# A change to a kernel

A Trainium2 kernel in Tile. Each change is traced through the code before it is run; then its result is given, and at the end why.

## The inputs

From the reference program:

~~~python
D_MODEL = 1024
BATCH = 1
SEQ = 1024
DEPTH = 1
GRID_W = 64
CTX_LEN = 256
ATT_HEADS = 16
ATT_KV_HEADS = 4
ATT_HEAD_DIM = 64
ATT_GROUP = ATT_HEADS // ATT_KV_HEADS
WINDOW = 128
ATT_BLOCK = 128
ROPE_BASE = 10000.0
ATT_SCALE = ATT_HEAD_DIM ** -0.5
ML_HEADS = 4
ML_QK_DIM = 128
ML_V_DIM = 256
ML_CHUNK = 128
D_FF = 2816
CONV_W = 3
EPS = 1e-6
NEG_INF = -1e30
ATT_Q_W = ATT_HEADS * ATT_HEAD_DIM
ATT_KV_W = ATT_KV_HEADS * ATT_HEAD_DIM
ML_QK_W = ML_HEADS * ML_QK_DIM
ML_V_W = ML_HEADS * ML_V_DIM
ML_GATE_W = 2 * 2 * ML_HEADS
IN_SPLITS = (ATT_Q_W, ATT_KV_W, ATT_KV_W, ML_QK_W, ML_QK_W, ML_V_W, ML_V_W, ML_GATE_W, D_MODEL, D_MODEL)
IN_W = ATT_Q_W + 2 * ATT_KV_W + 2 * ML_QK_W + 2 * ML_V_W + ML_GATE_W + 2 * D_MODEL
kernel_name = "hybrid_mlstm_swa_dit_layer"
_drawn_inputs = setup_inputs
def setup_inputs(seed: int = 0) -> dict:
    key = jax.random.key(seed)
    ks = jax.random.split(key, 24)
    f32 = jnp.float32
    def nrm(k, shape, scale):
        return jax.random.normal(k, shape, f32) * scale
    gate_offset = jnp.array([0.0, 3.0], f32).reshape(1, 1, 2, 1)
    return {
        "x": nrm(ks[0], (BATCH, SEQ, D_MODEL), 1.0),
        "c": nrm(ks[1], (BATCH, D_MODEL), 1.0),
        "ctx": nrm(ks[2], (BATCH, CTX_LEN, D_MODEL), 1.0),
        "c_ctx": nrm(ks[3], (D_MODEL,), 1.0),
        "w_mod": nrm(ks[4], (DEPTH, D_MODEL, 6 * D_MODEL), 0.5 * D_MODEL ** -0.5),
        "b_mod": nrm(ks[5], (DEPTH, 6 * D_MODEL), 0.02),
        "norm1_w": 1.0 + nrm(ks[6], (DEPTH, D_MODEL), 0.02),
        "w_in": nrm(ks[7], (DEPTH, D_MODEL, IN_W), D_MODEL ** -0.5),
        "q_norm_w": 1.0 + nrm(ks[8], (DEPTH, ATT_HEAD_DIM), 0.02),
        "k_norm_w": 1.0 + nrm(ks[9], (DEPTH, ATT_HEAD_DIM), 0.02),
        "attn_sink": nrm(ks[10], (DEPTH, ATT_HEADS), 0.5),
        "ml_gate_b": gate_offset + nrm(ks[11], (DEPTH, 2, 2, ML_HEADS), 0.3),
        "ml_norm_w": 1.0 + nrm(ks[12], (DEPTH, ML_V_W), 0.02),
        "w_branch_att": nrm(ks[13], (DEPTH, ATT_Q_W, D_MODEL), ATT_Q_W ** -0.5),
        "w_branch_ml": nrm(ks[14], (DEPTH, ML_V_W, D_MODEL), ML_V_W ** -0.5),
        "w_out": nrm(ks[15], (DEPTH, D_MODEL, D_MODEL), D_MODEL ** -0.5),
        "norm2_w": 1.0 + nrm(ks[16], (DEPTH, D_MODEL), 0.02),
        "w_up": nrm(ks[17], (DEPTH, D_MODEL, 2 * D_FF), D_MODEL ** -0.5),
        "conv_w": nrm(ks[18], (DEPTH, CONV_W, 2 * D_FF), CONV_W ** -0.5),
        "conv_b": nrm(ks[19], (DEPTH, 2 * D_FF), 0.02),
        "w_down": nrm(ks[20], (DEPTH, D_FF, D_MODEL), D_FF ** -0.5),
    }
def setup_inputs(seed=0):
    import zlib
    import numpy as np
    out = dict(_drawn_inputs(seed))
    spreads = {}
    factors = {'ctx': 4.151,
     'b_mod': 2.872,
     'norm1_w': 8.0,
     'q_norm_w': 8.0,
     'k_norm_w': 8.0,
     'attn_sink': 8.0,
     'ml_norm_w': 33.067,
     'norm2_w': 8.0,
     'conv_b': 8.0}
    for name, (base, spread) in spreads.items():
        noise = np.random.default_rng([zlib.crc32(name.encode()), seed]).standard_normal(out[name].shape)
        drawn = base * np.exp(spread * noise) if base else spread * noise
        out[name] = jnp.asarray(drawn.astype(out[name].dtype))
    for name, factor in factors.items():
        out[name] = (out[name] * factor).astype(out[name].dtype)
    return out
~~~

## The kernel

This version passes the check below. Parts that the changes do not touch are left out, as marked.

~~~python
import math
from contextlib import ExitStack
import concourse.bass as bass
import concourse.tile as tile
from concourse import mybir
from concourse._compat import with_exitstack
F32 = mybir.dt.float32
F32R = mybir.dt.float32r
AF = mybir.ActivationFunctionType
ALU = mybir.AluOpType
AX = mybir.AxisListType
PSUM = bass.MemoryType.PSUM
DRAM = bass.MemoryType.DRAM
P = 128
D = 1024
L = 1024
NCTX = 256
NT = NCTX + L
KT = D // P
NB = L // P
NCB = NCTX // P
NBLK = NT // P
HD = 64
NKV = 4
GRP = 4
MLH = 4
DQK = 128
DV = 256
DVA = 258
DFF = 2816
NFC = DFF // P
EPS = 1e-6
NEG = -1e30
class Ctx:
    pass
def copy_act(nc, out, in_, scale=1.0):
    return nc.scalar.activation(out, in_, AF.Copy, scale=scale)
def split_from(nc, hi, lo, src, eng="v"):
    h = copy_act(nc, hi, src)
    (nc.vector if eng == "v" else nc.gpsimd).tensor_tensor(lo, src, hi.bitcast(F32), op=ALU.subtract)
    return h
class Weights:
    def __init__(self, nc, tc, ctx, width, bufs, raw_bufs, name):
        self.nc = nc
        self.W = width
        self.name = name
        self.n = 0
        self.rp = ctx.enter_context(tc.tile_pool(name=f"{name}_raw", bufs=raw_bufs, reuse_waits="tile"))
        self.hp = ctx.enter_context(tc.tile_pool(name=f"{name}_h", bufs=bufs, reuse_waits="tile"))
        self.lp = ctx.enter_context(tc.tile_pool(name=f"{name}_l", bufs=bufs, reuse_waits="tile"))
    def pair(self, src, n, block=None):
# ... lines 52 to 54 left out
        if block is None:
            raw = self.rp.tile([P, 2, self.W], F32, tag="raw", name=f"{self.name}r{i}")[:, :, :n]
# ... lines 57 to 59 left out
        h = self.hp.tile([P, 2, self.W], F32R, tag="h", name=f"{self.name}h{i}")[:, :, :n]
        lo = self.lp.tile([P, 2, self.W], F32R, tag="l", name=f"{self.name}l{i}")[:, :, :n]
        split_from(nc, h, lo, raw)
        return h, lo
    def load(self, src, n, block=None):
        out = []
        for k2 in range(KT // 2):
            h, lo = self.pair(src[:, 2 * k2 : 2 * k2 + 2, :], n, block)
            for j in range(2):
                out.append((h[:, j], lo[:, j]))
        return out
def mm3(nc, ps, lhs, rhs, ls, rs, start=True, stop=True):
    n = len(lhs)
    for i in range(n):
        lh, ll = lhs[i]
        rh, rl = rhs[i]
        nc.tensor.matmul(ps, lh[:, ls], rh[:, rs], start=start and i == 0, stop=False)
        nc.tensor.matmul(ps, lh[:, ls], rl[:, rs], start=False, stop=False)
        nc.tensor.matmul(ps, ll[:, ls], rh[:, rs], start=False, stop=stop and i == n - 1)
def sl(a, n):
    return slice(a, a + n)
@with_exitstack
def layer_kernel(ctx: ExitStack, tc: tile.TileContext, A: dict, out: bass.AP, dbg=None):
    nc = tc.nc
    dbg = dbg or {}
    cp = ctx.enter_context(tc.tile_pool(name="cp", bufs=1, reuse_waits="tile"))
    dr = ctx.enter_context(tc.tile_pool(name="dr", bufs=1, space=DRAM, reuse_waits="tile"))
    ident = cp.tile([P, P], F32, name="ident")
    nc.sync.dma_start(ident, A["ident"])
    expo = cp.tile([P, 16], F32, name="expo")
    nc.gpsimd.memset(expo, -0.5)
    attT_d = dr.tile([D, L], F32, name="attT_d")
    mlT_d = dr.tile([D, L], F32, name="mlT_d")
    sga_d = dr.tile([D, L], F32, name="sga_d")
    sgm_d = dr.tile([D, L], F32, name="sgm_d")
    vecT = cp.tile([P, 256], F32, name="vecT")
    V_C, V_N1, V_N2, V_BM, V_CB, V_CW = 0, 16, 24, 32, 80, 124
    mods = cp.tile([P, 4, KT], F32, name="mods")
    m2 = cp.tile([P, 3, KT], F32, name="m2")
    g_d = [dr.tile([1, D], F32, name=f"g{i}_d") for i in range(2)]
    sil = cp.tile([P, KT, 2], F32, name="sil")
    psx = ExitStack()
    ps1 = psx.enter_context(tc.tile_pool(name="ps_mm", bufs=2, space=PSUM, reuse_waits="tile"))
    pst = psx.enter_context(tc.tile_pool(name="ps_tp", bufs=3, space=PSUM, reuse_waits="tile"))
    psx_s = ExitStack()
    pss = psx_s.enter_context(tc.tile_pool(name="ps_s", bufs=1, space=PSUM, reuse_waits="tile"))
    ph1 = ExitStack()
    hp = ph1.enter_context(tc.tile_pool(name="hTp", bufs=1, reuse_waits="tile"))
    hH = [hp.tile([P, L], F32R, name=f"hH{k}") for k in range(KT)]
    hL = [hp.tile([P, L], F32R, name=f"hL{k}") for k in range(KT)]
    hT = list(zip(hH, hL))
    gtile = hp.tile([P, NBLK, 16], F32, name="gtile")
    gb = hp.tile([P, 16], F32, name="gb")
    def mm_tile(name):
        return ps1.tile([P, 512], F32, tag="mm", name=name)
    def fl_tile(name):
        return ps1.tile([P, 512], F32, tag="fl", name=name, bufs=1)
    def tp_tile(name):
        return pst.tile([P, 512], F32, tag="tp", name=name)
    def s_tile(name):
        return pss.tile([P, 1024], F32, tag="s", name=name)
    kx_d = dr.tile([NCB, P, MLH * DQK], F32, name="kx_d")
    vx_d = dr.tile([NCB, P, MLH * DV], F32, name="vx_d")
    E = Ctx()
# ... lines 124 to 158 left out
def dump(nc, tc, src, dst):
    with tc.tile_pool(name="dump", bufs=2, reuse_waits="tile") as dp:
        for i in range(src.shape[0] // P):
            t = dp.tile([P, src.shape[1]], F32, tag="d", name=f"dump{i}")
            nc.sync.dma_start(t, src[i * P : (i + 1) * P])
            nc.sync.dma_start(dst[i * P : (i + 1) * P], t)
def mod_product(E, pool, n):
    nc, (i, k) = E.nc, divmod(n, KT)
    q, o = i // 2, i % 2 * 4
    if k == 0:
        E.macc = pool.tile([P, 512], F32, tag="macc", name=f"macc{i}", bufs=1)
        E.maccs[i] = E.macc
    w = pool.tile([P, 512], F32, tag="wmod", name=f"wmb{n}", bufs=1)
# ... lines 172 to 178 left out
def mod_row(E, pool, i, bank=None, row=None):
# ... lines 180 to 187 left out
    if i in (1, 7):
        pg = E.tp_tile(f"gT{q}") if bank is None else bank[:, P:]
        nc.tensor.transpose(pg[:KT, :P], E.m2[:, 0], E.ident)
        row = (pool.tile([P, 512], F32, tag="wmod", name=f"grow{q}", bufs=1) if row is None else row)[:KT, :P]
        nc.vector.tensor_copy(row, pg[:KT, :P])
        nc.sync.dma_start(E.g_d[q // 3].rearrange("o (k c) -> (o k) c", c=P), row)
def attention_setup(E, st):
    nc, tc, A = E.nc, E.tc, E.A
    ap = st.enter_context(tc.tile_pool(name="at1", bufs=1, reuse_waits="tile"))
    at = Ctx()
    maskA = ap.tile([P, 640], F32, name="maskA")
    mask7 = ap.tile([P, 512], F32, name="mask7")
    nsink = ap.tile([P, 16], F32, name="nsink")
    sink = ap.tile([P, 16], F32, name="sink")
    qw = ap.tile([P, 2, HD], F32, name="qw")
    TA = [ap.tile([P, NB, HD], F32, name=f"TA{i}") for i in range(2)]
    TB = [ap.tile([P, NB, HD], F32, name=f"TB{i}") for i in range(2)]
    def constants():
        nc.sync.dma_start(qw[:, 0], A["q_norm_w"].to_broadcast([P, HD]))
        nc.sync.dma_start(qw[:, 1], A["k_norm_w"].to_broadcast([P, HD]))
# ... lines 208 to 222 left out
    KcA = ap.tile([P, NKV, NCTX], F32R, name="KcA")
    KcB = ap.tile([P, NKV, NCTX], F32R, name="KcB")
    Vc = ap.tile([P, NCB, NKV, P], F32R, name="Vc")
    at.__dict__.update(maskA=maskA, mask7=mask7, nsink=nsink, sink=sink, qw=qw, TA=TA, TB=TB, KcA=KcA, KcB=KcB, Vc=Vc, constants=constants, tables=tables)
    return at
def stage_startup(E, at):
    nc, tc, A, ident, expo, vecT, mods = E.nc, E.tc, E.A, E.ident, E.expo, E.vecT, E.mods
    mm_tile, tp_tile, s_tile, wts = E.mm_tile, E.tp_tile, E.s_tile, E.wts
    H = KT // 2
    with ExitStack() as st:
        sp = st.enter_context(tc.tile_pool(name="st1", bufs=1, reuse_waits="tile"))
        wp = st.enter_context(tc.tile_pool(name="stw", bufs=2, reuse_waits="tile"))
        xp = st.enter_context(tc.tile_pool(name="stx", bufs=11, reuse_waits="tile"))
        def block(name):
            return xp.tile([P, D], F32, tag="x", name=name)
        rows = sp.tile([P, 2, P], F32, name="vrows")
# ... lines 239 to 247 left out
        ss = sp.tile([P, NBLK], F32, name="ss")
        rs = sp.tile([P, NBLK], F32, name="rs")
        def load(i):
            t = block(f"x{i}")
            src = A["ctx"][i * P : (i + 1) * P] if i < NCB else A["x"][(i - NCB) * P : (i - NCB + 1) * P]
            nc.sync.dma_start(t, src)
            return t
        def norm(i, t):
            junk = wp.tile([P, D], F32, tag="junk", name=f"xj{i}", bufs=1)
            nc.scalar.activation(junk, t, AF.Square, accum_out=ss[:, i : i + 1])
            nc.gpsimd.tensor_scalar(ss[:, i : i + 1], ss[:, i : i + 1], 1.0 / D, EPS, op0=ALU.mult, op1=ALU.add)
            nc.gpsimd.tensor_tensor(rs[:, i : i + 1], ss[:, i : i + 1], expo[:, 0:1], op=ALU.pow)
            nc.vector.tensor_scalar(t, t, rs[:, i : i + 1], None, op0=ALU.mult)
# ... lines 261 to 263 left out
        def modulation(i):
            mrow = sp.tile([P, 1024], F32, name=f"mrow{i}", tag="mrow")[:2]
# ... lines 266 to 276 left out
        def modulated(c, k, hi, lo, src, nm):
            w = hi.shape[1]
            f = sp.tile([P, 512], F32, tag="hf", name=f"hf{nm}", bufs=3)[:, :w]
            nc.scalar.activation(f, src, AF.Identity, bias=mods[:, 2 + c, k : k + 1], scale=mods[:, c, k : k + 1])
            split_from(nc, hi, lo, f)
        hc = [[sp.tile([P, NCTX], F32R, name=f"hc{x}{k}") for x in "HL"] for k in range(KT)]
        xc = []
        def turn_context(k2):
            pt = tp_tile(f"xct{k2}")
            for j in range(2):
                for c in range(NCB):
                    k = 2 * k2 + j
                    nc.tensor.transpose(
                        pt[:, (2 * j + c) * P : (2 * j + c + 1) * P], xc[c][:, k * P : (k + 1) * P], ident
                    )
            return pt
        def context(k2, pt):
            for j in range(2):
                k = 2 * k2 + j
                modulated(1, k, *hc[k], pt[:, j * NCTX : (j + 1) * NCTX], f"c{k}")
        for i in range(2):
            for k in range(KT):
                w = block(f"wm{i}_{k}")
                nc.sync.dma_start(w, A["w_modA"][i][:, k])
                for n in range(2):
                    nc.tensor.matmul(
                        pm[i][n], sil[:, k], w[:, n * 512 : (n + 1) * 512], start=k == 0, stop=k == KT - 1
                    )
                if i == 0 and k in (3, 4):
                    xc.append(load(k - 3))
            if i == 0:
# ... lines 308 to 318 left out
        def k_stack(kf, nh, name):
            w = nh * HD
            kk = wp.tile([P, 512], F32, tag="kk", name=f"kk{name}", bufs=1)
            kh = kk[:, : 2 * w].rearrange("p (h r d) -> p h r d", r=2, d=HD)
            kv = kf.rearrange("p (h d) -> p h d", d=HD)
            for r in range(2):
                copy_act(nc, kh[:, :, r].bitcast(F32R), kv)
            kl = wp.tile([P, 512], F32, tag="kl", name=f"kl{name}", bufs=1)
            kl4 = kl[:, : 2 * w].rearrange("p (h r d) -> p h r d", r=2, d=HD)
            for r in range(2):
                nc.vector.tensor_tensor(kl4[:, :, r].bitcast(F32R), kv, kh[:, :, r], op=ALU.subtract)
            return kk, kl
        def both(ps, w, n, ks):
            for k in ks:
                for c in range(NCB):
                    mm3(nc, ps[c][:, :n], hc[k : k + 2], w[k : k + 2], sl(c * P, P), sl(0, n), k == 0, k == KT - 2)
        X = {}
        def latent(t, k):
            pt = tp_tile(f"xt{t}_{k}")
            for c in range(4):
                nc.tensor.transpose(pt[:, c * P : (c + 1) * P], X[4 * t + c][:, k * P : (k + 1) * P], ident)
            hi, lo = E.hT[k]
            ts = sl(t * 512, 512)
            modulated(0, k, hi[:, ts], lo[:, ts], pt, f"{t}_{k}")
        pieces = [(t, k) for t in range(2) for k in range(KT)]
        def latents(n):
            for _ in range(min(n, len(pieces))):
                t, k = pieces.pop(0)
                if k == 0:
                    for c in range(4):
                        norm(NCB + 4 * t + c, X[4 * t + c])
                latent(t, k)
# ... lines 351 to 362 left out
        def context_keys():
            for c in range(NCB):
                ps = pkc[c]
                sq = wp.tile([P, 256], F32, tag="sq", name=f"sqc{c}", bufs=1)
                nc.scalar.activation(sq, ps[:, :256], AF.Square)
                rstd = wp.tile([P, 4], F32, tag="ssc", name=f"ssc{c}", bufs=2)
# ... lines 369 to 371 left out
                kf = wp.tile([P, 256], F32, tag="qf", name=f"kcf{c}", bufs=2)
# ... lines 373 to 383 left out
        cs = sp.tile([P, NB, HD], F32, name="cs")
        for i in range(4):
# ... lines 386 to 391 left out
            for k in range(0, KT, 2):
# ... lines 393 to 395 left out
                latents(1)
                if i == 1 and k < 4:
                    for c in range(2 * k, 2 * k + 4, 2):
                        X[4 + c // 2] = load(NCB + 4 + c // 2)
# ... lines 400 to 403 left out
            for c in range(NCB):
                ps = pcx[c]
                kvx = wp.tile([P, 388], F32, tag="kvx", name=f"kvx{i}_{c}", bufs=3)
# ... lines 407 to 416 left out
def stage_attention(E, st, at):
# ... lines 418 to 421 left out
    kp = st.enter_context(tc.tile_pool(name="atk", bufs=2, reuse_waits="tile"))
    wp = st.enter_context(tc.tile_pool(name="atw", bufs=2, reuse_waits="tile"))
    pp = st.enter_context(tc.tile_pool(name="atp", bufs=4, reuse_waits="tile"))
    fp = st.enter_context(tc.tile_pool(name="atf", bufs=2, reuse_waits="tile"))
    dp = st.enter_context(tc.tile_pool(name="atm", bufs=1, reuse_waits="tile"))
    G = {}
    S1, S2, S3, S4 = {}, {}, {}, {}
    def proj(g, b):
        if b == 0:
            G[g] = dict(
                w=wts.load(A["w_att0"] if g == 0 else A["w_att"][g - 1], 400 if g == 0 else 384),
                KA=kp.tile([P, L], F32R, tag="KA", name=f"KA{g}"),
                KB=kp.tile([P, L], F32R, tag="KB", name=f"KB{g}"),
                V=kp.tile([P, NB, P], F32R, tag="V", name=f"V{g}"),
# ... lines 436 to 442 left out
        V = G[g]["V"]
        copy_act(nc, V[:, b, 0:HD], ps[:, 320:384])
        nc.vector.tensor_tensor(V[:, b, HD:P], ps[:, 320:384], V[:, b, 0:HD].bitcast(F32), op=ALU.subtract)
        sq = wp.tile([P, 320], F32, tag="sq", name=f"sq{n}", bufs=1)
        nc.scalar.activation(sq, ps[:, :320], AF.Square)
        ss = wp.tile([P, 8], F32, tag="ss", name=f"ss{n}", bufs=6)
# ... lines 449 to 452 left out
        qf = wp.tile([P, 320], F32, tag="qf", name=f"qf{n}", bufs=2)
        t2 = wp.tile([P, 320], F32, tag="t2", name=f"t2{n}", bufs=2)
# ... lines 455 to 459 left out
            def tb(T, a, z):
                return T[:, b, None, a:z].to_broadcast([P, nh, z - a])
# ... lines 462 to 466 left out
    def stacks(g, b):
        n = f"{g}_{b}"
        qf, ss = S1.pop((g, b))
        kf = wp.tile([P, 2, HD], F32, tag="kf", name=f"kf{n}", bufs=2)
# ... lines 471 to 475 left out
        QT = wp.tile([P, 512], F32R, tag="QT", name=f"QT{n}", bufs=3)
# ... lines 477 to 487 left out
    def scores(g, b):
# ... lines 489 to 492 left out
        W = nl + NCTX
        off = 512 - nl
        mask = maskA[:, 128:640] if b == 0 else (mask7 if b == NB - 1 else maskA)
        KA, KB = G[g]["KA"], G[g]["KB"]
        st4 = wp.tile([P, 16], F32, tag="st", name=f"st{n}", bufs=4)
        Ps = []
        for h in range(4):
# ... lines 500 to 505 left out
            pm = pp.tile([P, 640], F32, tag="P", name=f"P{n}_{h}", bufs=8)
# ... lines 507 to 522 left out
    def pv(g, b):
# ... lines 524 to 528 left out
        def values(kb):
            ph, plo = parts[kb]
            v = G[g]["V"][:, b0 + kb] if kb < b1 - b0 else Vc[:, kb - (b1 - b0), g]
            nc.tensor.matmul(po, v, ph, start=kb == 0, stop=False)
            nc.tensor.matmul(po, v, plo, start=False, stop=kb == nk - 1)
        for kb in range(nk):
# ... lines 535 to 537 left out
            ph = pp.tile([P, 512], F32R, tag="ph", name=f"ph{n}_{kb}", bufs=3)
            plo = pp.tile([P, 512], F32R, tag="pl", name=f"pl{n}_{kb}", bufs=3)
# ... lines 540 to 545 left out
        o2 = wp.tile([HD, 512], F32, tag="o2", name=f"o2{n}", bufs=1)
# ... lines 547 to 552 left out
    FW = {}
    def filler(n):
        c, t = n // 2, n % 2
        if t == 0:
            fh = fp.tile([P, KT, P], F32R, tag="fh", name=f"fh{c}")
            fl = fp.tile([P, KT, P], F32R, tag="fl", name=f"fl{c}")
            for i in range(2):
                raw = wts.rp.tile([P, 2, 400], F32, tag="raw", name=f"fr{c}_{i}").rearrange("p a b -> p (a b)")
# ... lines 561 to 566 left out
        o = fp.tile([P, 512], F32, tag="fo", name=f"fo{c}_{t}", bufs=1)
# ... lines 568 to 570 left out
    SKIPS = (6, 12, 18)
    seq = [(g, b) for g in range(NKV) for b in range(NB)]
    N = len(seq)
    for n in range(N + 5):
# ... lines 575 to 580 left out
        if 0 <= n - 4 < N:
            pv(*seq[n - 4])
        if n not in SKIPS and n < N + len(SKIPS):
            filler(n - sum(s < n for s in SKIPS))
        if n < N:
            for i in range(3 * n // 2, 3 * (n + 1) // 2):
                mod_product(E, dp, i)
def stage_mlstm(E, st):
    nc, tc, A, ident, expo, hT, wts, dr = E.nc, E.tc, E.A, E.ident, E.expo, E.hT, E.wts, E.dr
    mm_tile, tp_tile, s_tile, mlT_d, gtile = E.mm_tile, E.tp_tile, E.s_tile, E.mlT_d, E.gtile
    E.psx_s.close()
    psd = E.psx_s.enter_context(tc.tile_pool(name="ps_d", bufs=2, space=PSUM, reuse_waits="tile"))
    E.d_tile = lambda name: psd.tile([P, 512], F32, tag="d", name=name)
    mp = st.enter_context(tc.tile_pool(name="ml1", bufs=1, reuse_waits="tile"))
    kp = st.enter_context(tc.tile_pool(name="mlk", bufs=13, reuse_waits="tile"))
    vp = st.enter_context(tc.tile_pool(name="mlv", bufs=13, reuse_waits="tile"))
    mlw = mp.tile([P, 2 * MLH], F32, name="mlw")
    nc.sync.dma_start(mlw, A["ml_norm_w"])
    mlmask = mp.tile([P, 2, P], F32, name="mlmask")
    nc.sync.dma_start(mlmask, A["mlmask"])
    ones2 = mp.tile([P, 4], F32, name="ones2")
    nc.gpsimd.memset(ones2, 0.0)
    nc.gpsimd.memset(ones2[:, 0:1], 1.0)
    zz = mp.tile([P, P], F32, name="zz")
    nc.gpsimd.memset(zz, 0.0)
    ones = mp.tile([P, P], F32, name="onesm")
    nc.gpsimd.memset(ones, 1.0)
    def b512(name):
        return bp.tile([P, 512], F32R, tag="b512", name=name)
    H = {}
    def orders(h):
        f = list(range(NBLK))
        bk = [1, 0] + list(range(NBLK - 1, NCB - 1, -1))
        return [(0, f), (1, bk)] if h % 2 == 0 else [(1, bk), (0, f)]
    def v_tiles(h, j, src):
        vh = vp.tile([P, DVA], F32R, tag="VH", name=f"VH{h}_{j}")
        vl = vp.tile([P, DVA], F32R, tag="VL", name=f"VL{h}_{j}")
        nc.gpsimd.tensor_copy(vh[:, DV:DVA], ones2[:, 0:2])
        nc.gpsimd.tensor_copy(vl[:, DV:DVA], ones2[:, 2:4])
        split_from(nc, vh[:, 0:DV], vl[:, 0:DV], src)
        return vh, vl
    def proj_kv(h):
        w = wts.load(A["w_ml"][h], 384)
        ks, vs = [None] * NBLK, [None] * NBLK
        for j in orders(h)[0][1]:
            k = kp.tile([P, DQK], F32, tag="k", name=f"k{h}_{j}")
            if j < NCB:
                nc.sync.dma_start(k, E.kx_d[j][:, h * DQK : (h + 1) * DQK])
                vr = kp.tile([P, DV], F32, tag="vr", name=f"vr{h}_{j}", bufs=2)
                nc.sync.dma_start(vr, E.vx_d[j][:, h * DV : (h + 1) * DV])
                vs[j] = v_tiles(h, j, vr)
            else:
                ps = mm_tile(f"kv{h}_{j}")
                mm3(nc, ps[:, :384], hT, w, sl((j - NCB) * P, P), sl(0, 384))
                copy_act(nc, k, ps[:, 0:DQK], scale=DQK ** -0.5)
                vs[j] = v_tiles(h, j, ps[:, 128:384])
            ks[j] = k
            if h == 0 and j - NCB in (0, 3, 6):
                branch_sums()
        H.setdefault(h, {}).update(k=ks, V=vs)
    def proj_q(h):
        w = wts.load(A["w_mlqo"][h], 384)
        H.setdefault(h, {})["wqo"] = w
        qT = []
        for t in range(2):
            ps = mm_tile(f"q{h}_{t}")
            mm3(nc, ps, w, hT, sl(0, DQK), sl(t * 512, 512))
            qh, ql = b512(f"qh{h}_{t}"), b512(f"ql{h}_{t}")
            split_from(nc, qh, ql, ps)
            qT.append((qh, ql))
        H[h]["qT"] = qT
    def trans_k(h):
        kT = []
        for t in range(2):
            pt = tp_tile(f"kT{h}_{t}")
            for c in range(4):
                nc.tensor.transpose(pt[:, c * P : (c + 1) * P], H[h]["k"][NCB + 4 * t + c], ident)
            kh, kl = b512(f"kh{h}_{t}"), b512(f"kl{h}_{t}")
            split_from(nc, kh, kl, pt)
            kT.append((kh, kl))
        H[h]["kT"] = kT
    def proj_o(h):
        w = H[h]["wqo"]
        sgs = [rp.tile([P, 4, DV], F32, tag="sg", name=f"sg{h}_{t}", bufs=2) for t in range(2)]
        for cc in range(NB) if h % 2 else range(NB - 1, -1, -1):
            ps = mm_tile(f"mo{h}_{cc}")
            mm3(nc, ps[:, :DV], hT, w, sl(cc * P, P), sl(DQK, DV))
            fn = AF.Sigmoid if h == MLH - 1 else AF.Copy
            nc.scalar.activation(sgs[cc // 4][:, cc % 4], ps[:, :DV], fn)
        H[h]["sg"] = sgs
    GC = {}
    def gate_math():
        with ExitStack() as s2:
            gp = s2.enter_context(tc.tile_pool(name="gt", bufs=1, reuse_waits="tile"))
            def t128(name):
                return gp.tile([P, P], F32, name=name)
            lf = gp.tile([P, NBLK, 8], F32, name="lf")
            gv = gtile.rearrange("p j (d f h) -> p j d f h", d=2, f=2)
            fin = gp.tile([P, NBLK, 8], F32, name="fin")
            nc.vector.tensor_copy(fin.rearrange("p j (d h) -> p j d h", d=2), gv[:, :, :, 1])
            e = gp.tile([P, NBLK, 8], F32, name="ge")
            nc.scalar.activation(e, fin, AF.Abs)
            nc.scalar.activation(e, e, AF.Exp, scale=-1.0)
            u1 = gp.tile([P, NBLK, 8], F32, name="gu")
            nc.vector.tensor_scalar(u1, e, 1.0, None, op0=ALU.add)
            nc.scalar.activation(lf, u1, AF.Ln)
            r1 = gp.tile([P, NBLK, 8], F32, name="gr")
            nc.vector.tensor_scalar(r1, u1, -1.0, None, op0=ALU.add)
# ... lines 689 to 696 left out
            def place(dst, src_of):
                d4 = dst.rearrange("p (d x) -> p d x", d=2)
                f3 = d4[:, 0, 0:40].rearrange("p (h j) -> p h j", h=4)
                b3 = d4[:, 1, 0:40].rearrange("p (h j) -> p h j", h=4)
                nc.vector.tensor_copy(f3, src_of(0, 0, NBLK))
                nc.vector.tensor_copy(b3[:, :, 1::-1], src_of(1, 0, NCB))
                nc.vector.tensor_copy(b3[:, :, NBLK - 1 : NCB - 1 : -1], src_of(1, NCB, NBLK))
# ... lines 704 to 706 left out
            def to_rows(src, name):
                pt = tp_tile(f"gT{name}")
                nc.tensor.transpose(pt[:, :P], src, ident)
                o = t128(name)
                nc.vector.tensor_copy(o[0:64], pt[0:64, :P])
                nc.vector.tensor_copy(o[64:128], pt[64:128, P - 1 :: -1] if False else pt[64:128, 0:P][:, ::-1])
                return o
# ... lines 714 to 722 left out
            row = gp.tile([1, 3 * P], F32, name="grow_s")
            nc.vector.tensor_copy(row[:, 0 : 2 * P], pr[0:1, 0 : 2 * P])
            mrow = gp.tile([1, P], F32, name="gmrow")
            nc.vector.memset(mrow, 0.0)
            sc = gp.tile([1, 16], F32, name="gsc")
# ... lines 728 to 737 left out
            mprev = gp.tile([P, 1], F32, name="gmp")
# ... lines 739 to 753 left out
            dec = mp.tile([P, P], F32, name="dec")
            nc.vector.tensor_copy(dec, pd[:, :P])
            def nat(src, name):
                o = t128(name)
                nc.vector.tensor_copy(o[0:64], src[0:64])
                nc.vector.tensor_copy(o[64:128], src[64:128, ::-1])
                return o
            un = nat(u, "gun")
            u_d = dr.tile([P, P], F32, name="u_d")
# ... lines 763 to 768 left out
            call = mp.tile([P, 512], F32, name="gcall")
            nc.vector.tensor_copy(call, pcs)
            GC.update(u_d=u_d, dec=dec, col=lambda nm, r: call[:, cols[nm] + r : cols[nm] + r + 1])
    def rowidx(d, h, c):
        if d == 0:
            j = c
        else:
            j = (NCB - 1 - c) if c < NCB else NCB + (NBLK - 1 - c)
        return d * 64 + h * NBLK + j
    DM = {}
    def decays(h):
        for i in range(2):
            for d, _ in orders(h):
                t = i ^ d
                u = DM[h, t, d] = wp.tile([P, 4, P], F32, tag="ub", name=f"ub{h}_{t}_{d}", bufs=4)
# ... lines 784 to 792 left out
    EARLY = 2
    def states(h):
        col, ks, VA = GC["col"], H[h]["k"], H[h]["V"]
        Cs = [None, None]
        CHL = [{}, {}]
        def update(d, i, c):
            r = rowidx(d, h, c)
            nm = f"{h}_{d}_{i}"
            kh = wp.tile([P, DQK], F32R, tag="kwh", name=f"kwh{nm}", bufs=3)
            kl = wp.tile([P, DQK], F32R, tag="kwl", name=f"kwl{nm}", bufs=3)
            wk = col("wK", r)
            E.kw = nc.gpsimd.tensor_scalar(kh, ks[c], wk, 1.0, op0=ALU.mult, op1=ALU.mult)
            nc.vector.scalar_tensor_tensor(kl, ks[c], wk, kh.bitcast(F32), op0=ALU.mult, op1=ALU.subtract)
            pd = psd.tile([P, 512], F32, tag="d", name=f"dC{nm}")
            mm3(nc, pd[:, :DVA], [(kh, kl)], [VA[c]], sl(0, P), sl(0, DVA))
            if i == 0:
                Cs[d] = wp.tile([P, DVA], F32, tag=f"C{d}", name=f"C{nm}", bufs=1)
                nc.vector.tensor_copy(Cs[d], pd[:, :DVA])
            else:
                nc.vector.scalar_tensor_tensor(
                    Cs[d], Cs[d], GC["dec"][:, r : r + 1], pd[:, :DVA], op0=ALU.mult, op1=ALU.add
                )
            if i >= NCB - 1:
                ch = wp.tile([P, DVA], F32R, tag=f"CH{d}", name=f"CH{nm}", bufs=3)
                cl = wp.tile([P, DVA], F32R, tag=f"CL{d}", name=f"CL{nm}", bufs=3)
                split_from(nc, ch, cl, Cs[d])
                CHL[d][i + 1] = (ch, cl)
# ... lines 820 to 823 left out
    def core(h):
# ... lines 825 to 828 left out
        SD = [[None, None], [None, None]]
# ... lines 830 to 840 left out
        hf = rp.tile([P, NB, DV], F32, tag="hf", name=f"hf{h}", bufs=1)
        def output(d, i, c, first):
# ... lines 843 to 850 left out
            num = wp.tile([P, 260], F32, tag="num", name=f"nm{nm}", bufs=3)
# ... lines 852 to 873 left out
    def halves(h):
        return (1, 0) if h % 2 == 0 else (0, 1)
    def readout(h):
        hf, sgs = H[h]["hf"], H[h]["sg"]
        for t in halves(h):
            if h < MLH - 1:
                nc.scalar.activation(sgs[t], sgs[t], AF.Sigmoid)
            rr = rp.tile([P, 8], F32, tag="rr", name=f"rr{h}_{t}", bufs=2)
            for c in range(4):
                junk = rp.tile([P, 512], F32, tag="mo", name=f"rj{h}_{t}_{c}", bufs=2)
# ... lines 884 to 889 left out
    def turn(h):
        hf = H[h]["hf"]
        for t in halves(h):
            for v in range(2):
                pt = tp_tile(f"mt{h}_{t}_{v}")
                for c in range(4):
                    nc.tensor.transpose(pt[:, c * P : (c + 1) * P], hf[:, 4 * t + c, v * P : (v + 1) * P], ident)
                o = rp.tile([P, 512], F32, tag="mo", name=f"mo{h}_{t}_{v}", bufs=2)
                nc.scalar.activation(o, pt, AF.Copy, scale=mlw[:, 2 * h + v : 2 * h + v + 1])
                nc.sync.dma_start(mlT_d[h * DV + v * P : h * DV + (v + 1) * P, t * 512 : (t + 1) * 512], o)
    E.sums_d = {n: dr.tile([P, 4, KT // 2, 512], F32, name=f"{n}_d") for n in ("s_ba", "t_at", "s_bm")}
    SUMS = [(n, i) for n in ("s_ba", "t_at", "s_bm") for i in range(KT // 2)]
    def branch_sums():
        n, i = SUMS.pop(0)
        two = [rp.tile([P, 4, DV], F32, tag="sg", name=f"{n}{i}_{j}", bufs=2) for j in range(2)]
        x, y, z, w = [t.rearrange("p c d -> p (c d)")[:, o : o + 512] for t in two for o in (0, 512)]
        tt = nc.vector.tensor_tensor
        if n[0] == "s":
            wb = A["w" + n[1:]]
            for o, src in ((x, wb[0, :, i]), (y, wb[1, :, i]), (z, wb[1, :, i + 4]), (w, wb[0, :, i + 4])):
                nc.scalar.dma_start(o, src)
            tt(z, y, z, op=ALU.add)
            tt(y, x, y, op=ALU.subtract)
            tt(x, z, x, op=ALU.subtract)
            tt(w, w, x, op=ALU.subtract)
            res = z, x, y, w
        else:
            for o, r, t in ((x, i, 0), (y, i, 1), (w, i + 4, 0), (z, i + 4, 1)):
                nc.scalar.dma_start(o, E.attT_d[r * P : (r + 1) * P, t * 512 : (t + 1) * 512])
            tt(x, y, x, op=ALU.subtract)
            tt(y, z, y, op=ALU.subtract)
            tt(z, z, x, op=ALU.subtract)
            tt(w, w, z, op=ALU.subtract)
            res = x, z, y, w
        for j, o in enumerate(res):
            nc.sync.dma_start(E.sums_d[n][:, j, i], o)
    gate_math()
    bp = st.enter_context(tc.tile_pool(name="mlb", bufs=15, reuse_waits="tile"))
    wp = st.enter_context(tc.tile_pool(name="mlw", bufs=2, reuse_waits="tile"))
    rp = st.enter_context(tc.tile_pool(name="mlr", bufs=2, reuse_waits="tile"))
    proj_kv(0)
    trans_k(0)
    states(0)
    proj_q(0)
    decays(0)
    for h in range(MLH):
        core(h)
        if h + 1 < MLH:
            decays(h + 1)
        proj_o(h)
        readout(h)
        if h + 1 < MLH:
            proj_kv(h + 1)
            states(h + 1)
        turn(h)
        if h + 1 < MLH:
            proj_q(h + 1)
            trans_k(h + 1)
            for _ in range((3, 3, 3)[h]):
                branch_sums()
def stage_tail(E, st):
    nc, tc, A, ident, expo, vecT, dr, out, dbg = E.nc, E.tc, E.A, E.ident, E.expo, E.vecT, E.dr, E.out, E.dbg
    attT_d, mlT_d, sga_d, sgm_d = E.attT_d, E.mlT_d, E.sga_d, E.sgm_d
    mm_tile, tp_tile, s_tile = E.mm_tile, E.tp_tile, E.s_tile
    V_N2, V_BM, V_CB, V_CW = 24, 32, 80, 124
    tp1 = st.enter_context(tc.tile_pool(name="tl1", bufs=1, reuse_waits="tile"))
    sX, sA = ExitStack(), ExitStack()
    left = lambda name, bufs: sX.enter_context(tc.tile_pool(name=name, bufs=bufs, reuse_waits="tile"))
    xts = [left(f"xt{i}", 8) for i in range(6)]
    rawp, op4p, op2p = left("ffr", 2), left("ffo", 10), left("ffq", 4)
    xts.append(left("xt6", 8))
    nx = [0]
    def op4(name, dt=F32R):
        return op4p.tile([P, 1024], dt, tag="o4", name=name)
    def op2(name, dt=F32R):
        return op2p.tile([P, 512], dt, tag="o2", name=name)
    def load_raw(src, nm, ks=range(2)):
        raws = {}
        for k4 in ks:
            raws[k4] = raw = rawp.tile([P, 4, 512], F32, tag="raw", name=f"{nm}r{k4}")
            for k2 in range(2):
                E.lastw = nc.sync.dma_start(raw[:, 2 * k2 : 2 * k2 + 2], src[:, 4 * k4 + 2 * k2 : 4 * k4 + 2 * k2 + 2, :])
        return raws
    def load_w(src, nm, gate=None, ks=range(2), raws=None):
        out = []
        for k4 in ks:
            raw = (raws or load_raw(src, nm, [k4]))[k4]
            for k2 in range(2):
                if gate is not None:
                    two = raw[:, 2 * k2 : 2 * k2 + 2]
                    nc.vector.tensor_tensor(two, two, gate[:, None, :].to_broadcast([P, 2, 512]), op=ALU.mult)
                h, lo = op4(f"{nm}h{k4}_{k2}"), op4(f"{nm}l{k4}_{k2}")
                E.wh = split_from(nc, h, lo, raw[:, 2 * k2 : 2 * k2 + 2].rearrange("p k c -> p (k c)"))
                for j in range(2):
                    out.append((h[:, j * 512 : (j + 1) * 512], lo[:, j * 512 : (j + 1) * 512]))
        return out
    xm_d = dr.tile([L, D], F32, name="xm_d")
    y1_d = dr.tile([D, L], F32, name="y1_d")
    sM = ExitStack()
    mp = sM.enter_context(tc.tile_pool(name="tlm", bufs=1, reuse_waits="tile"))
    gp = sM.enter_context(tc.tile_pool(name="tlg", bufs=1, reuse_waits="tile"))
    def x512(name, dt=F32R, pool=None):
        if pool is None:
            pool = nx[0] % 56 // 8
            nx[0] += 1
        return xts[pool].tile([P, 512], dt, tag="x", name=name)
    g1b = tp1.tile([P, D], F32, name="g1b")
    g2b = tp1.tile([P, D], F32, name="g2b")
    m2 = E.m2[:, 1:3]
    tiles = [(n, t, c) for n in range(2) for t in range(2) for c in range(4)]
    def place(n, t, c):
        r0 = n * 512 + c * P
        return slice(r0, r0 + P), slice(t * 512, (t + 1) * 512)
    def ahead(pool, src, tag, nm, bufs, order):
        got, todo = {}, list(order)
        def take(*which):
            while todo and (which not in got or len(got) < bufs - 4):
                j = todo.pop(0)
                got[j] = pool.tile([P, 512], F32, tag=tag, name=f"{nm}{j[0]}{j[1]}{j[2]}", bufs=bufs)
                rs, ts = place(*j)
                nc.scalar.dma_start(got[j], src[rs, ts])
            return got.pop(which, None)
        return take
    t0, t1 = slice(0, 512), slice(512, 1024)
    tt = nc.vector.tensor_tensor
    def factors(src, wb, T, S):
        rows = lambda k, t: lambda k0: src[(k + k0) * P : (k + k0 + 2) * P, t].rearrange("(k p) t -> p k t", p=P)
        cols8 = lambda n, k: lambda k0: wb[n][:, k + k0 : k + k0 + 2]
        sums = lambda s, i: lambda k0: s[:, i, k0 : k0 + 2]
        return [
            (rows(0, t0), cols8(0, 0)), (rows(4, t0), cols8(0, 4)), (sums(T, 1), sums(S, 1)), (sums(T, 0), sums(S, 0)),
            (sums(T, 2), sums(S, 2)), (rows(4, t1), sums(S, 3)), (sums(T, 3), cols8(1, 4)),
        ]
    sd = E.sums_d
    FACT = {
# ... lines 1025 to 1027 left out
    HOME = {"a": (6, 0, 2, 5) * 3 + (6, 0), "m": (3, 5, 2) * 4 + (5, None)}
    ML, SPLIT = {}, {}
    def ml_sums(i):
        if i == 0:
            for m in (0, 1):
                ML[m] = rawp.tile([P, 4, 512], F32, tag="raw", name=f"tm{m}")
# ... lines 1034 to 1043 left out
    def operand(nm, i, x):
        p, k0 = i // 2, i % 2 * 2
        if nm == "m" and x == "a" and p in (2, 3, 4, 6):
            raw = ML[{2: 1, 3: 0, 4: 2, 6: 3}[p]][k0 : k0 + 2]
        else:
            if nm == "a" and x == "w" and i < 2:
                raw = rawp.tile([P, 2, 512], F32, tag="raw", name=f"b{nm}{x}r{i}")
# ... lines 1051 to 1060 left out
    def operands(nm, i):
        return list(zip(operand(nm, i, "a"), operand(nm, i, "w")))
# ... lines 1063 to 1070 left out
    def branch(nm, sg_d, pool):
        nonlocal y1
        u2, m1 = [[x512(f"b{nm}{u}{c}", F32, pool) for c in range(4)] for u in "um"]
        got, before = {}, y1
        def fetch(j):
            for q in quarters[4 * j : 4 * j + 4]:
                rs, ts = place(*q)
                got[q] = [gp.tile([P, 512], F32, tag="sg", name=f"sg{nm}{q[0]}{q[1]}{q[2]}", bufs=8), None]
                nc.scalar.dma_start(got[q][0], sg_d[rs, ts])
                if nm == "m" and j == 0:
                    fetch1(q)
        def fetch1(q):
            rs, ts = place(*q)
            got[q][1] = mp.tile([P, 512], F32, tag="y1", name=f"y1{q[0]}{q[1]}{q[2]}", bufs=4)
            nc.scalar.dma_start(got[q][1], y1_d[rs, ts])
        def gated(q, c, src, dst=None):
# ... lines 1087 to 1101 left out
            with ExitStack() as pin:
                if 0 and (nm, i) in SPLIT:
                    pin.enter_context(tc.issue_after(SPLIT[nm, i].ins))
                split_from(nc, yh, yl, sg)
            yT[q[1]][q[0] * 4 + c] = (yh, yl)
        X, Y = sets if nm == "a" else sets[::-1]
        for p in range(7):
            ps = (X, Y)[p % 2]
            for i in (2 * p, 2 * p + 1):
                if queue:
                    ready.append(operands(*queue.pop(0)))
                if i in FETCH[nm]:
                    fetch(FETCH[nm].index(i))
                if nm == "m" and i == 7:
                    for c in range(4):
                        fetch1((1, 1, c))
                if nm == "a" and i in SUMS_AT:
                    ml_sums(SUMS_AT.index(i))
                for j, (a, w) in enumerate(ready.pop(0)):
                    k = i % 2 * 2 + j
                    for c in range(4):
                        cs = sl(c * P, P)
                        product(nc, ps[c], [(w[0][:, cs], w[1][:, cs])], [a], p in (0, 1, 3) and k == 0, k == 3)
            for c in range(4):
                if p == 0:
# ... lines 1127 to 1143 left out
    SUMS_AT = (4, 6, 8, 10)
    FETCH = dict(a=(0, 4, 6, 12), m=(0, 4, 9, 12))
# ... lines 1146 to 1149 left out
    def norm_factors():
        nc.vector.scalar_tensor_tensor(m2[:, 1], m2[:, 1], 1.0, vecT[:, V_N2 : V_N2 + KT], op0=ALU.add, op1=ALU.mult)
        nc.vector.tensor_scalar(m2[:, 1], m2[:, 1], float(D) ** 0.5, None, op0=ALU.mult)
    sM.close()
    accp = sA.enter_context(tc.tile_pool(name="accp", bufs=8, side="right", reuse_waits="tile"))
    acc = [None] * NB
    for b in (4, 5, 6, 7, 0, 1, 2, 3):
        acc[b] = accp.tile([P, D], F32, tag="a", name=f"acc{b}")
        nc.sync.dma_start(acc[b], A["x"][b * P : (b + 1) * P])
    xj = tp1.tile([P, 640], F32, name="xj")[:, :512]
    def project(n, b, w):
        ps = mm_tile(f"op{n}_{b}")
        mm3(nc, ps, yT[b // 4], w, sl((b % 4) * P, P), sl(0, 512))
        half = acc[b][:, n * 512 : (n + 1) * 512]
        if n == 0:
            o = op2(f"og{b}", F32)
            E.og = nc.vector.tensor_tensor(o, ps, g1b[:, 0:512], op=ALU.mult)
            nc.vector.tensor_tensor(half, o, half, op=ALU.add)
        else:
            nc.vector.tensor_tensor(half, ps, half, op=ALU.add)
            nc.sync.dma_start(xm_d[b * P : (b + 1) * P], acc[b])
    RS = {}
    def square(b, n=1):
        if n == 0:
            RS[b] = tp1.tile([P, 4], F32, name=f"rrx{b}")
        rr = RS[b]
        sq = nc.scalar.activation(xj, acc[b][:, n * 512 : (n + 1) * 512], AF.Square, accum_out=rr[:, n : n + 1])
        if n == 0:
            return sq
        nc.gpsimd.tensor_scalar(rr[:, 2:3], rr[:, 0:1], rr[:, 1:2], D * EPS, op0=ALU.add, op1=ALU.add)
        nc.gpsimd.tensor_tensor(rr[:, 3:4], rr[:, 2:3], expo[:, 0:1], op=ALU.pow)
    def scale(b, dst=None):
        nc.vector.tensor_scalar(acc[b] if dst is None else dst, acc[b], RS[b][:, 3:4], None, op0=ALU.mult)
    H = KT // 2
    B = {}
    homes = dict(b11=5, b21=6, t2=4, t1=0, b22=1, t3=2, t4=3)
    def put(m, k, src, s=slice(0, 512)):
        if B.setdefault(m, [None] * H)[k] is None:
            B[m][k] = [x512(f"{m}{x}{k}", pool=homes[m]) for x in "hl"]
        split_from(nc, *[o[:, s] for o in B[m][k]], src)
    def affine(f, pt, k):
        nc.scalar.activation(f, pt, AF.Identity, bias=m2[:, 0, k : k + 1], scale=m2[:, 1, k : k + 1])
    def raw0(k):
        return acc[k // 2][:, (k % 2) * 512 : (k % 2 + 1) * 512]
    def first_half(k0):
        for k in range(k0, k0 + H):
            pt = tp_tile(f"x2t{k}")
            for c in range(4):
                nc.tensor.transpose(pt[:, c * P : (c + 1) * P], xs[c][k // 4][:, (k % 4) * P : (k % 4 + 1) * P], ident)
            affine(raw0(k), pt, k)
            put("b11" if k < H else "b21", k % H, raw0(k))
# ... lines 1201 to 1218 left out
    def t3(g, k):
        f = RAW[g][k]
        sub(f[:, cols[0]], f[:, cols[1]], f[:, cols[0]])
    def put_t1(g):
        for k in range(H):
            put("t1", k, raw0(k)[:, cols[g]], cols[g])
    NK = NFC // 2
    T = dr.tile([P, 4, NK, 512], F32, name="wt_d")
    E.w_early = 3
    def weight_sums(k, a0, a1, b0, b1, eng=None):
        for w, i, o in ((a0, 0, k), (a1, 1, k), (b0, 0, NK + k), (b1, 1, NK + k)):
            (eng or nc.sync).dma_start(w, A["w_dn"][i, :, o])
        sub(a0, a1, a0)
        sub(a1, b1, a1)
        sub(b1, b1, a0)
        sub(b0, b0, b1)
        for i, o in enumerate((a0, b1, a1, b0)):
            nc.sync.dma_start(T[:, i, k], o)
    psc = E.psx_s
    U = Units(
        nc, lambda j: A["w_up"][j], lambda n: rawp.tile([P, KT, 256], F32, tag="raw", name=n), op4, op2,
        lambda tag, n: dict(A=mm_tile, F=E.fl_tile, B=tp_tile, C=lambda n: E.c_tile(n))[tag](n),
        lambda tag, n: accp.tile([P, L], F32, tag="a", name=n), B,
# ... lines 1242 to 1257 left out
    psc = st.enter_context(tc.tile_pool(name="ps_c", bufs=2, space=PSUM, reuse_waits="tile"))
    E.c_tile = lambda n: psc.tile([P, 512], F32, tag="C", name=n)
# ... lines 1260 to 1310 left out
def product(nc, ps, lhs, rhs, start, stop=True):
    n = len(lhs)
    for i in range(n):
        (lh, ll), (rh, rl) = lhs[i], rhs[i]
        nc.tensor.matmul(ps, lh, rh, start=start and i == 0, stop=False, skip_group_check=True)
        nc.tensor.matmul(ps, lh, rl, start=False, stop=False, skip_group_check=True)
        nc.tensor.matmul(ps, ll, rh, start=False, stop=stop and i == n - 1, skip_group_check=True)
class Units:
    def __init__(self, nc, src, raw, op4, op2, bank, out, B):
        self.nc, self.src, self.raw, self.op4, self.op2, self.bank, self.out, self.B = nc, src, raw, op4, op2, bank, out, B
        self.raws, self.R1, self.mid, self.S, self.Q = {}, {}, {}, {}, {}
    @staticmethod
    def v(t):
        return t.rearrange("p (k c) -> p k c", c=P)
    @staticmethod
    def op(pair, o):
        return pair[o : o + 4]
    def pair(self, j, nm, new, src):
        p = self.v(new(f"{nm}h{j}")), self.v(new(f"{nm}l{j}"))
        split_from(self.nc, *p, src)
        return [(p[0][:, k], p[1][:, k]) for k in range(p[0].shape[1])]
    def lead(self, j):
        self.raws[j] = raw = self.raw(f"ur{j}")
        self.nc.sync.dma_start(raw, self.src(j))
        if j != 2:
            self.R1[j] = self.pair(j, "r1", self.op4, raw[:, :, 0:P])
    def lead_first(self, j):
        raw = self.v(self.op4(f"uf{j}", F32))
        self.nc.sync.dma_start(raw, self.src(j)[:, :, 0:P])
        self.R1[j] = self.pair(j, "r1", self.op4, raw)
    def first_mm(self, j):
        nc, B, r1 = self.nc, self.B, self.R1.pop(j)
        pa, pc = self.bank("F" if j == 2 else "A", f"pa{j}"), self.bank("C", f"pc{j}")
        product(nc, pa, self.op(r1, 0), B["b11"], True)
        product(nc, pc, self.op(r1, 4), B["b21"], True)
        self.mid[j] = pa, pc
    def first_ev(self, j):
        nc = self.nc
        pa, pc = self.mid[j]
        ua = self.out("u", f"ua{j}")
        copy_act(nc, ua[:, 0:512], pa)
        nc.vector.tensor_tensor(ua[:, 0:512], pc, ua[:, 0:512], op=ALU.add)
        self.mid[j] = pa, ua
    def first(self, j):
        self.first_mm(j)
        self.first_ev(j)
    def prep(self, j):
        raw, t = self.raws[j], self.nc.vector.tensor_tensor
        a11, a21, a22 = raw[:, 0:4, 0:P], raw[:, 0:4, P:256], raw[:, 4:8, P:256]
        s12 = self.v(self.op4(f"s12_{j}", F32))
        t(s12[:, 0:4], a21, a22, op=ALU.add)
        t(s12[:, 4:8], s12[:, 0:4], a11, op=ALU.subtract)
        self.S[j] = s12
        self.Q[j] = [self.pair(j, "q1", self.op4, s12)]
    def prep2(self, j):
        raw, t = self.raws.pop(j), self.nc.vector.tensor_tensor
        a11, a12, a21, a22 = raw[:, 0:4, 0:P], raw[:, 4:8, 0:P], raw[:, 0:4, P:256], raw[:, 4:8, P:256]
        s34 = self.v(self.op4(f"s34_{j}", F32))
        t(s34[:, 0:4], a11, a21, op=ALU.subtract)
        t(s34[:, 4:8], a12, self.S.pop(j)[:, 4:8], op=ALU.subtract)
        self.Q[j] += [self.pair(j, "q2", self.op4, s34), self.pair(j, "r2", self.op2, a22)]
    def prep_apart(self, j, new):
        raw, t = self.raws[j], self.nc.vector.tensor_tensor
        a11, a12, a21, a22 = raw[:, 0:4, 0:P], raw[:, 4:8, 0:P], raw[:, 0:4, P:256], raw[:, 4:8, P:256]
        s1, s2, s3, s4 = [self.v(new(f"s{i}_{j}", F32)) for i in range(1, 5)]
        t(s1, a21, a22, op=ALU.add)
        t(s2, s1, a11, op=ALU.subtract)
        t(s4, a12, s2, op=ALU.subtract)
        t(s3, a11, a21, op=ALU.subtract)
        self.Q[j] = [sum([self.pair(j, f"q1{i}", new, s) for i, s in enumerate((s1, s2))], [])]
        self.S[j] = s3, s4
    def prep2_apart(self, j):
        h, lo = [self.v(self.op4(f"q2{x}{j}")) for x in "hl"]
        for i, s in enumerate(self.S.pop(j)):
            split_from(self.nc, h[:, 4 * i : 4 * i + 4], lo[:, 4 * i : 4 * i + 4], s)
        r2 = self.pair(j, "r2", self.op2, self.raws.pop(j)[:, 4:8, P:256])
        self.Q[j] += [[(h[:, k], lo[:, k]) for k in range(8)], r2]
# ... lines 1388 to 1409 left out
def stage_ffn(E, st):
    nc, tc, A, vecT, dr, out = E.nc, E.tc, E.A, E.vecT, E.dr, E.out
    xm_d, g2b, U, ur = E.xm_d, E.g2b, E.U, E.accp
    V_CB, V_CW = 80, 124
    sA, sX = E.sA, E.sX
    NK, H = NFC // 2, slice(0, 512)
    f_d = dr.tile([DFF, L], F32, name="f_d")
    s1_d, s2_d = [dr.tile([NK * P, L], F32, name=f"{n}_d") for n in ("fs1", "fs2")]
    T, weight_sums = E.T, E.weight_sums
    rawp, op4, op2 = E.rawp, E.op4, E.op2
    def conv_gate(j, ua, ug):
        res = []
        for u, ch in ((ua, j), (ug, NFC + j)):
            r = ur.tile([P, L], F32, tag="a", name=f"cv{j}_{ch}")
            def cw(i):
                return vecT[:, V_CW + 44 * i + ch : V_CW + 44 * i + ch + 1]
# ... lines 1426 to 1436 left out
    def hidden_sums(k, fb):
        fa, o = [ur.tile([P, L], F32, tag="a", name=f"f{x}{k}") for x in "as"]
        nc.sync.dma_start(fa, f_d[k * P : (k + 1) * P])
        tt(o[:, t0], fa[:, t0], fa[:, t1], op=ALU.subtract)
        tt(fa[:, t1], fa[:, t1], fb[:, t1], op=ALU.add)
        tt(fa[:, t0], fa[:, t1], fa[:, t0], op=ALU.subtract)
        tt(o[:, t1], fb[:, t0], fa[:, t0], op=ALU.subtract)
        nc.sync.dma_start(s1_d[k * P : (k + 1) * P], fa)
        nc.sync.dma_start(s2_d[k * P : (k + 1) * P], o)
    def rows(src, k0, cs):
        return lambda k, n: src[(k0 + k) * P : (k0 + k + n) * P, cs].rearrange("(k p) t -> p k t", p=P)
    def wrows(n, k0):
        return lambda k, m: A["w_dn"][n][:, k0 + k : k0 + k + m]
    def trows(i):
        return lambda k, m: T[:, i, k : k + m]
    PRODS = [
# ... lines 1453 to 1462 left out
    def operands(i):
        p, k0, n = pieces[i]
        if i % 7 < 2:
            raw = rawp.tile([P, 2, D], F32, tag="raw", name=f"dr{i}")
# ... lines 1467 to 1481 left out
    def sums(j, a):
        if 0 <= j < NK:
            if j >= E.w_early:
                weight_sums(j, *[w[:, t] for w in [ur.tile([P, L], F32, tag="a", name=f"w{x}{j}") for x in "ab"] for t in (t0, t1)])
        elif j >= NK:
            hidden_sums(j - NK, a)
# ... lines 1488 to 1508 left out
    dx = st.enter_context(tc.tile_pool(name="ffx", bufs=4, side="right", reuse_waits="tile"))
    U2 = [E.x512(f"u2_{c}", F32, 3) for c in range(4)]
    U4 = [E.x512(f"u4_{c}", F32, 3) for c in range(4)]
    def finish(q, ps, add):
# ... lines 1513 to 1515 left out
        for c in range(4):
            x = dx.tile([P, 512], F32, tag="xm", name=f"xm{q}{c}")
# ... lines 1518 to 1528 left out
    def ahead(q, add):
        r, ns = q[0], (t0, t1)[q[1]]
        xm = []
        for c in range(4):
            x = dx.tile([P, 512], F32, tag="xm", name=f"xa{c}")
            nc.sync.dma_start(x, xm_d[(4 * r + c) * P : (4 * r + c + 1) * P, ns])
            tt(add[c], add[c], g2b[:, ns], op=ALU.mult)
            tt(x, x, add[c], op=ALU.add)
            xm.append(x)
        return xm
    LAST = list(range(48, 64))
    def last_row():
        n = LAST.pop(0)
        i, k = divmod(n, KT)
        macc, w = U4[i % 2], U4[2 + n % 2]
        nc.sync.dma_start(w, A["w_modB"][i][:, k])
        if k == 0:
            E.maccs[i] = macc
            nc.vector.tensor_scalar(macc, w, E.sil[:, 0:1], None, op0=ALU.mult)
        else:
            nc.vector.scalar_tensor_tensor(macc, w, E.sil[:, k : k + 1], macc, op0=ALU.mult, op1=ALU.add)
    TAIL = 3
# ... lines 1551 to 1554 left out
    for p in range(7):
# ... lines 1556 to 1558 left out
        if p == 6:
            XM = ahead((1, 0), U2)
        while ix < len(pieces) and pieces[ix][0] == p:
            ops += ready[ix] if ix < len(ready) else operands(ix)
            ix += 1
# ... lines 1564 to 1570 left out
            for k in range(n0, min(len(ops), NK - TAIL if p == 6 else NK)):
                (fh, fl), w = ops[k]
                for c in range(4):
                    cs = sl(c * P, P)
                    product(nc, ps[c], [(fh[:, cs], fl[:, cs])], [w], first and k == 0, k == NK - 1)
        if p == 0:
            for c in range(4):
# ... lines 1578 to 1603 left out
    def pk(w):
        return np.ascontiguousarray(w.reshape(-1, P, w.shape[1]).transpose(1, 0, 2))
# ... lines 1606 to 1632 left out
    def halves(w):
        return np.stack([pk(w[:, :512]), pk(w[:, 512:])])
# ... lines 1635 to 1658 left out
def kernel(**inputs):
# ... lines 1660 to 1664 left out
    A = {
        k: nc.dram_tensor(f"in_{k}", v.shape, mybir.dt.from_np(v.dtype), kind="ExternalInput").ap()
        for k, v in arrays.items()
    }
    out = nc.dram_tensor("out_0", (L, D), F32, kind="ExternalOutput").ap()
# ... lines 1670 to 1674 left out
~~~

## The check

Each version is built for the chip and then run in the instruction-level simulator with its race detector on. The run must end, and the outputs must be finite and agree with the reference within bounds. A version can fail by a data race, a semaphore race, a deadlock, NaN or inf, wrong values, a read of memory that it has not written, or a refusal by the build. The simulator fills memory that was never written with NaN and refuses most reads of bytes that still belong to an earlier tile. Tile gives a tile its slot at its first write; tiles of one tag take their slots in the order in which the code first writes them, while other ready work may be reordered; a deadlock over slots is found when the kernel is built. The race detector takes semaphore waits and drains, with what follows from them, as order. Queue order serves between TensorE's matmuls and transposes, except in the row-tile case below; on another engine it does not order a compute instruction's write after an earlier compute instruction's read, whatever the distance. It also counts as data races, when nothing orders them, two engines on one PSUM bank and 32-partition quadrant, reads included; two matmuls from different row tiles of one tiling mode into one bank and quadrant; and two Pool instructions in which different Q7 cores both read or both write the same 16 partitions, the cores being counted from each operand's start partition. A wait on an engine's compute instruction covers its earlier compute instructions. Most reads of SBUF or PSUM bytes last written under another tensor's name are refused, padding included.

## Change 1, to the kernel above

~~~diff
--- before.py
+++ after.py
@@ -635,7 +635,7 @@
                 copy_act(nc, k, ps[:, 0:DQK], scale=DQK ** -0.5)
                 vs[j] = v_tiles(h, j, ps[:, 128:384])
             ks[j] = k
-            if h == 0 and j - NCB in (0, 3, 6):
+            if h == 0 and j - NCB in (0, 3):
                 branch_sums()
         H.setdefault(h, {}).update(k=ks, V=vs)
     def proj_q(h):
~~~

### Trace

1. The diff has one hunk, in `proj_kv` of `stage_mlstm`. The tuple `(0, 3, 6)` becomes `(0, 3)`, so `branch_sums()` runs on fewer trips of the `h == 0` loop. It touches the list `SUMS`, the `rp` tag `sg` (bufs=2), and the DRAM tiles `E.sums_d`. No PSUM bank, semaphore, shape or operand form changes.

2. Trips in `proj_kv(0)`. `orders(0)[0][1]` is the forward list 0..9, because `h % 2 == 0` gives `(0, f)` first. With NCB = 2, `j - NCB` is 0 at j = 2, 3 at j = 5 and 6 at j = 8. The old code called three times, the new code calls twice. At j = 8 the projection, `v_tiles` and `ks[j] = k` still run.

3. The other calls. The main loop has `for _ in range((3, 3, 3)[h]): branch_sums()` under `h + 1 < MLH`, so h = 0, 1, 2 give 9 calls. `proj_kv(h + 1)` has h at least 1 and adds none. The total was 3 + 9 = 12 and is now 2 + 9 = 11.

4. What the list holds. `SUMS = [(n, i) for n in ("s_ba", "t_at", "s_bm") for i in range(KT // 2)]` has KT // 2 = 4, so 12 entries. Each call does `SUMS.pop(0)`. Old: exactly emptied. New: 11 pops, the last being `("s_bm", 2)`; `("s_bm", 3)` stays in the list. Nothing printed pops it later or asserts on an empty list.

5. Does the earlier shift upset the other entries? Calls in `proj_kv(0)` now take s_ba 0 and 1. The h = 0 trips take s_ba 2, s_ba 3 and t_at 0; h = 1 takes t_at 1, 2, 3; h = 2 takes s_bm 0, 1, 2. The t_at entries load `E.attT_d`, and each moves one call later, never earlier, so its producers in attention have no less lead than before. That closes the ordering worry for them.

6. Can the `sg` slots deadlock? Each call takes two `sg` tiles and consumes them at once; `proj_o` also takes two. Removing one whole pair, with its loads, subtractions and stores, takes away its own waits with it and leaves the rotation parity of two intact. No waiter remains for the removed pair, so the tag still turns over.

7. Who writes `sums_d["s_bm"][:, :, 3]`? The only printed writer is `nc.sync.dma_start(E.sums_d[n][:, j, i], o)`, j = 0..3. For s_bm it now runs with i = 0, 1, 2. The tile is `[P, 4, KT // 2, 512]`, so index 3 of the third axis is never stored: 4 blocks of [128, 512] F32, 2 KiB per row each. The pool `dr` has bufs=1 and the tile has its own name, so no earlier writer supplies those bytes under this name.

8. Is index 3 read? `stage_tail` has `sd = E.sums_d` and `sums = lambda s, i: lambda k0: s[:, i, k0 : k0 + 2]`. In `factors` the weight side uses `sums(S, 1)`, `sums(S, 0)`, `sums(S, 2)` and `sums(S, 3)`. `operand` sets `p, k0 = i // 2, i % 2 * 2`, so k0 is 0 and 2. At k0 = 2 the slice is 2:4, which includes index 3. The lines of `FACT` that bind S are left out, as is the loading part of `operand`; the printed names still give one S for each of the branches "a" and "m", and `s_bm` is built from `A["w_bm"]`.

9. Could the ML branch skip these weights? `operand` diverts `nm == "m"` only when `x == "a"`, to the `ML` tiles. For `x == "w"` it goes to the else branch, so the stored sums are loaded for p = 2, 3, 4, 5. The first such odd half is i = 5, p = 2, with `sums(S, 1)` at k0 = 2, half of which has never been written.

10. What the bytes hold. The check states that never-written memory is filled with NaN, and a read of memory not written is itself a listed failure. Left alone, the values would pass through `split_from` into the products, so finite wrong values are not expected. The read comes before any product.

11. Weighing: no race, slot cycle or build rule appears in the change. The missing twelfth call leaves one quarter of `s_bm` unwritten on every schedule, and the tail's DMA reads it. The forecast is a read of never-written memory; NaN on the way is the alternative name for the same fault.

Verdict before the run: it reads memory that it has not written, or goes out of bounds (chance of passing: 3 in 100).

### Result

The version produced NaN or inf.

~~~text
NonfiniteError: s_bm_d_7428 has 65536 nan elements, 50%
~~~

## Trying a fix

Steps 7 and 9: `s_bm_d_7428` is `E.sums_d["s_bm"]`; its 65536 NaN elements are 128 x 512, the unwritten index 3, 50% of a two-block read. A twelfth `branch_sums()` call must be supplied; the `h == 0` trip takes it, restoring later trips' entries.

~~~diff
--- before.py
+++ after.py
@@ -946,5 +946,5 @@
             proj_q(h + 1)
             trans_k(h + 1)
-            for _ in range((3, 3, 3)[h]):
+            for _ in range((4, 3, 3)[h]):
                 branch_sums()
 def stage_tail(E, st):
~~~

The calls become 2 + 4 + 3 + 3 = 12, so `SUMS` empties exactly and `("s_bm", 3)` is stored. The extra pair of `sg` tiles comes after `readout(0)` and before `proj_o(1)`, and is released by its own stores, so two slots suffice. `t_at` 0 and 1 still follow attention. A pop from an empty list or a slot cycle is the only new risk, and neither appears in the count; a pass is expected. Chance of passing: 96 in 100.

The patched version passed the check.

The pass confirms that a twelfth call closes the fault and that the `sg` slots still turn over; the patched version was not run on a chip. It cures: the missing block of `s_bm` is computed and stored. The cut in `proj_kv(0)` stays, but the total is twelve calls again, because the h = 0 trip now makes four in a row. By the count, raising h = 1 or h = 2 instead would also supply the call (not run).

## Why change 1 failed

Each `branch_sums()` call stores one entry of `SUMS`, so the calls must number as many as the entries before the tail reads `E.sums_d`. The rule comes from the code, with the check's statement that unwritten memory is NaN. Before the change the two counts were equal, and nothing else protected the last entry.

A chip would be harmed too: by the code nothing writes that quarter of the sums, so it would multiply whatever HBM held there (not run).

The trace in hindsight. Cause right: steps 3, 4, 7 and 8 decide it. The run reports the fault as NaN in `s_bm_d`, which step 11 gave only as "the alternative name for the same fault"; its forecast of "a read of never-written memory" describes the cause rather than the reported form.

Steps 8 and 9 rested on the left-out lines of `FACT` and `operand` for `S`; the message's tensor name and its share of NaN bear their reading out. No second fault was named, and the patched version showed none.

To carry over. When a change alters how often a helper that pops a work list is called, add up all its call sites against the list's length, then look for a reader of the entry left over.
